# A change to a kernel

A Trainium2 kernel in raw Bass. Each change is traced through the code before it is run; then its result is given, and at the end why.

## The inputs

From the reference program:

~~~python
D_MODEL = 1024
BATCH = 1
SEQ = 512
DEPTH = 1
HEAD_DIM = 64
A_HEADS = 8
DIL_PATTERNS = ((128, 1), (512, 4), (2048, 16))
DIL_BLOCK = 128
B_HEADS = 8
B_KV_HEADS = 2
B_GROUP = B_HEADS // B_KV_HEADS
CMP_LEN = 32
CMP_STRIDE = 16
CMP_HIDDEN = 128
SEL_BLOCK = 64
SEL_TOPN = 16
SEL_Q_CHUNK = 64
CMP_OVERLAP = (1.0, 2.0, 2.0, 2.0, 1.0)
WIN_LEN = 512
WIN_BLOCK = 128
N_BRANCH = 3
REL_BUCKETS = 32
REL_MAX_DIST = 2048
N_HEADS_TOTAL = A_HEADS + B_HEADS
FFN_HIDDEN = ((-(-8 * D_MODEL // 3)) + 255) // 256 * 256
RMS_EPS = 1e-6
A_WIDTH = A_HEADS * HEAD_DIM
B_WIDTH = B_HEADS * HEAD_DIM
KV_WIDTH = B_KV_HEADS * HEAD_DIM
GATE_WIDTH = B_HEADS * N_BRANCH
IN_SPLITS = (A_WIDTH, A_WIDTH, A_WIDTH, B_WIDTH, KV_WIDTH, KV_WIDTH, KV_WIDTH, KV_WIDTH, KV_WIDTH, KV_WIDTH, GATE_WIDTH)
IN_WIDTH = sum(IN_SPLITS)
SCALE = HEAD_DIM ** -0.5
DEPTH_2 = 2
GRID_W = 64
CTX_LEN = 256
AXIS_DIM = HEAD_DIM // 2
ROPE_THETA = 10000.0
EPS = 1e-6
Q_BLOCK = 128
N_MOD = 6
GLA_HEADS = 4
def setup_inputs(seed=0):
    out = dict(first_inputs(seed))
    for name, value in second_inputs(seed + 1).items():
        if name != "x":
            out[name + "_2"] = value
    return out
def setup_inputs(seed=0):
    import zlib
    import numpy as np
    out = dict(_drawn_inputs(seed))
    spreads = {}
    factors = {'norm1_g': 4.904,
     'rel_bias': 3.523,
     'cmp_k_b1': 8.0,
     'cmp_v_b1': 5.941,
     'norm2_g': 3.127,
     'norm_mix_2': 5.705,
     'norm_ffn_2': 3.452,
     'gla_gate_b_2': 4.685,
     'gla_out_norm_2': 8.0,
     'att_q_norm_2': 8.0,
     'att_k_norm_2': 8.0,
     'swa_sink_2': 8.0,
     'swa_q_norm_2': 8.0,
     'swa_k_norm_2': 8.0,
     'router_group_b_2': 7.654,
     'router_expert_b_2': 7.583}
    for name, (base, spread) in spreads.items():
        noise = np.random.default_rng([zlib.crc32(name.encode()), seed]).standard_normal(out[name].shape)
        drawn = base * np.exp(spread * noise) if base else spread * noise
        out[name] = jnp.asarray(drawn.astype(out[name].dtype))
    for name, factor in factors.items():
        out[name] = (out[name] * factor).astype(out[name].dtype)
    return out
~~~

## The kernel

This version passes the check below. Parts that the changes do not touch are left out, as marked.

~~~python
from contextlib import ExitStack
import itertools
import numpy as np
import concourse.bass as bass
from concourse import mybir
F32 = mybir.dt.float32
U8, U32, I32 = mybir.dt.uint8, mybir.dt.uint32, mybir.dt.int32
ALU = mybir.AluOpType
ACT = mybir.ActivationFunctionType
AXX = mybir.AxisListType.X
P = 128
D = 1024
DK = D // P
SEQ, CTX = 512, 256
ST, CT = SEQ // P, CTX // P
NT = ST + CT
# ... lines 17 to 22 left out
KC, VC, KSL, VSL, KW, VW, GL = (2048 + 128 * i for i in range(7))
# ... lines 24 to 27 left out
ROW = 640
# ... lines 29 to 34 left out
NEXP, NGRP, EXH = 16, 4, 256
# ... lines 36 to 41 left out
SLOT = 2048
# ... lines 43 to 88 left out
    def __init__(self, sem):
        self.sem, self.total = sem, 0
    def reserve(self, n):
        base = self.total
        self.total += n
        return base
class Chain:
    def __init__(self, eng, sem):
        self.eng, self.sem, self.n = eng, sem, 0
    def step(self, ins):
        ins.then_inc(self.sem, 1)
        self.n += 1
    def wait(self):
        if self.n:
            self.eng.wait_ge(self.sem, self.n)
class Banks:
    def __init__(self, k, owners, first=0, count=8, lane=0, turn=0):
        self.k, self.owners, self.first, self.count, self.turn = k, owners, first, count, turn
        self.full_sem, self.taken_sems = k.lanes[lane]
        self.full = self.full_sem.reserve(len(owners))
        self.base = {e: self.taken_sems[e].reserve(sum(o == e for o in owners)) for e in ("act", "dve")}
    def bank(self, u):
        return self.k.ps[:, (self.first + (u + self.turn) % self.count) % 8, :]
# ... lines 112 to 114 left out
    def taken(self, eng, v):
        o = self.owners[v]
        eng.wait_ge(self.taken_sems[o].sem, self.base[o] + self.owners[:v + 1].count(o))
# ... lines 118 to 126 left out
    def __init__(self, k):
        self.k = k
    def tensor(self, pe):
        pass
    def vector(self, dve, ch):
        pass
# ... lines 133 to 137 left out
    def __init__(self, k, *parts):
        super().__init__(k)
        self.parts = parts
# ... lines 141 to 143 left out
    def vector(self, dve, ch):
        for s in self.parts:
            s.vector(dve, ch)
# ... lines 147 to 154 left out
class Ring:
    def __init__(self, k):
        self.k, self.loads, self.next = k, [], 0
        self.landed_at, self.count = [], [0] * SLOTS
        self.early, self.behind = set(), {}
# ... lines 160 to 167 left out
    def await_landed(self, pe, n):
        pe.wait_ge(self.k.landed[n % SLOTS], self.landed_at[n])
# ... lines 170 to 186 left out
    def load(self, sp, n):
        for place, src in self.loads[n]:
            sp.dma_start(place(self.slot(n)), src).then_inc(self.k.landed[n % SLOTS], 16)
# ... lines 190 to 198 left out
    src = w[k0 * P:(k0 + kn) * P, c0:c0 + cn].rearrange("(c p) n -> p c n", p=P)
    return k.rg.plan([(lambda s: s[:, 0:kn * cn].rearrange("p (c n) -> p c n", c=kn), src)])
class Linear(Stage):
    def __init__(self, k, lhs, nk, w, width, tiles, take, owners=None, rows=P, norm=None):
        super().__init__(k)
        self.lhs, self.tiles, self.take_fn, self.nk, self.rows = lhs, tiles, take, nk, rows
        self.blocks = []
# ... lines 206 to 210 left out
        self.banks = Banks(k, owners or alternate(n))
        done = lambda eng, i: self.banks.taken(eng, n - len(tiles) + i)
        self.norm = norm(done) if callable(norm) else norm and TileNorm(k, norm, done, 0 if n == 8 else 4, inside=True)
        self.stores = callable(norm)
        self.begun, self.between, self.after = 0, None, None
# ... lines 216 to 218 left out
    def begin(self, pe, tiles):
        self.begun = tiles
        c0, cn, slots = self.blocks[0]
        k0, kn, n = slots[0]
        self.k.rg.await_landed(pe, n)
        w = self.k.rg.slot(n)[:, 0:kn * cn].rearrange("p (c n) -> p c n", c=kn)
        for i, t in enumerate(self.tiles[:tiles]):
            for c in range(kn):
                pe.matmul(self.banks.bank(i)[:, 0:cn], self.lhs(k0 + c, t), w[:, c, :], start=(c == 0), stop=False)
    def tensor(self, pe):
        k, u0 = self.k, 0
        for c0, cn, slots in self.blocks[:-1] if self.norm else self.blocks:
            for si, (k0, kn, n) in enumerate(slots):
                k.rg.await_landed(pe, n)
# ... lines 233 to 275 left out
        for c0, cn, _ in self.blocks:
# ... lines 277 to 285 left out
    def vector(self, dve, ch):
        self._take(dve, "dve", ch)
        if self.norm:
            self.norm.vector(dve, ch)
# ... lines 290 to 293 left out
class DownBySeven(Stage):
# ... lines 295 to 317 left out
        self.norm = norm(self.tile_done)
# ... lines 319 to 348 left out
    def tensor(self, pe):
        k, both = self.k, (0, 1)
        low2, high1, high2 = self.quadrant(1, 0), self.quadrant(0, 1), self.quadrant(1, 1)
        low1 = self.quadrant(0, 0)
        for j in range(3):
            k.rg.await_landed(pe, self.b11[j])
            self.part(pe, "P1", high1, self.loaded(self.b11, j), j, both).then_inc(k.parts_full.sem, 1)
        self.after_sum(pe, ("T1", 2))
        for j in range(3):
            self.part(pe, "P5", self.extra, self.blended(j), j, both, 0 if j else 9).then_inc(k.parts_full.sem, 1)
        self.after_sum(pe, "S2")
        for j in range(3):
# ... lines 361 to 363 left out
            self.part(pe, "P6", high1, self.blended(j), j, both, 1 if j == 2 else 0).then_inc(k.parts_full.sem, 1)
        for j in range(3):
            self.after_sum(pe, ("T4", min(j + 1, 2)))
            self.part(pe, "P4", low2, self.blended(j), j, both, 1 if j < 2 else 0).then_inc(k.parts_full.sem, 1)
        self.after_add(pe, ("P1", 1, "l"))
        for j in range(3):
            self.after_sum(pe, ("T3", min(j + 1, 2)))
            self.part(pe, "P7", low1, self.blended(j), j, both, (5, 1, 0)[j]).then_inc(k.parts_full.sem, 1)
        self.after_add(pe, ("P4", 1, "l"))
        for j in range(3):
            k.rg.await_landed(pe, self.b21_again[j])
            self.part(pe, "P2", high2, self.loaded(self.b21_again, j), j, both).then_inc(k.parts_full.sem, 1)
# ... lines 376 to 387 left out
    def vector(self, dve, ch):
# ... lines 389 to 399 left out
        def first(j):
# ... lines 401 to 476 left out
        self.norm = TileNorm(k, norm, self.tile_done, 0, inside=True)
        self.between, self.after = None, None
# ... lines 479 to 582 left out
def copy(eng, name, out, src, scale=None):
    if name == "act":
        return eng.activation(out, src, ACT.Copy, scale=1.0 if scale is None else scale)
    if scale is None:
        return eng.tensor_copy(out, src)
    return eng.tensor_scalar(out, src, scale, None, ALU.mult)
class Norm(Stage):
    def __init__(self, k, sets, banks=8):
        super().__init__(k)
        self.sets = sets
        self.tiles = [t for ts, _, _ in sets for t in ts]
        self.units = [(i, c) for i in range(len(sets)) for c in range(DK)]
        self.banks = Banks(k, alternate(len(self.units)), 0, banks)
        self.sq = k.norm_squares.reserve(len(self.tiles))
        self.rt = k.norm_roots.reserve(1)
        self.hn = k.norm_rows.reserve(len(self.tiles))
# ... lines 599 to 607 left out
    def vector(self, dve, ch):
# ... lines 609 to 611 left out
        dve.tensor_scalar(k.ss2[:, t0:t1], k.ss[:, t0:t1], 1.0 / D, EPS, ALU.mult, ALU.add).then_inc(k.norm_mean.sem, 1)
# ... lines 613 to 618 left out
    def tensor(self, pe):
        k = self.k
        for u, (i, c) in enumerate(self.units):
            ts = self.sets[i][0]
            if c == 0:
                pe.wait_ge(k.norm_rows.sem, self.hn + self.tiles.index(ts[-1]) + 1)
# ... lines 625 to 628 left out
    def _take(self, eng, name):
        k = self.k
        for u, (i, c) in enumerate(self.units):
            if self.banks.owners[u] != name:
                continue
            ts, gain, shift = self.sets[i]
# ... lines 635 to 644 left out
def norm_stage(k, sets, banks=8):
# ... lines 646 to 648 left out
class TileNorm(Stage):
    def __init__(self, k, sets, ready, first, hn=None, inside=False):
        super().__init__(k)
        self.sets, self.ready = sets, ready
        self.tiles = [t for ts, _, _ in sets for t in ts]
        self.hn = k.HN if hn is None else hn
        self.pairs = [t for ts, _, _ in sets for t in ts[::2]]
        self.behind = {2 * p + 2: [p] for p in range(len(self.pairs) - 1)} if inside else {}
        self.rest = range(len(self.pairs) - 1 if inside else 0, len(self.pairs))
        self.units = [(i, t, c) for i, x in enumerate(sets) for t in x[0][::2] for c in range(0, DK, 2)]
        self.banks = Banks(k, alternate(len(self.units)), first, 4, lane=2)
        n = len(self.tiles)
        self.squares, self.roots, self.rows = k.norm_squares.reserve(n), k.norm_roots.reserve(n), k.norm_rows.reserve(n)
    def scalar(self, act, ch):
        for i in range(len(self.tiles)):
            self.square(act, i)
            for p in self.behind.get(i, ()):
                self.take(act, "act", p)
        for p in self.rest:
            self.take(act, "act", p)
    def square(self, act, i):
        k, t = self.k, self.tiles[i]
        self.ready(act, i)
        act.activation(self.hn[:, t, :], k.X[:, t, :], ACT.Square, accum_out=k.ss[:, t:t + 1]).then_inc(k.norm_squares.sem, 1)
        act.wait_ge(k.norm_squares.sem, self.squares + i + 1)
        act.activation(k.ss2[:, t:t + 1], k.ss[:, t:t + 1], ACT.Sqrt, scale=1.0 / D, bias=k.eps).then_inc(k.norm_roots.sem, 1)
    def tile(self, dve, ch, i):
# ... lines 676 to 679 left out
        dve.tensor_scalar(self.hn[:, t, :], k.X[:, t, :], k.rstd[:, t:t + 1], None, ALU.mult).then_inc(k.norm_rows.sem, 1)
    def vector(self, dve, ch):
        for p in self.rest:
            self.take(dve, "dve", p)
# ... lines 684 to 689 left out
    def turn(self, pe, p):
        k = self.k
        pe.wait_ge(k.norm_rows.sem, self.rows + 2 * p + 2)
        for u in range(4 * p, 4 * p + 4):
            i, t, c = self.units[u]
            self.banks.may_fill(pe, u)
            for j in range(4):
                at = (c + j // 2) * P
                last = pe.transpose(self.banks.bank(u)[:, j * P:(j + 1) * P], self.hn[:, t + j % 2, at:at + P], k.ident[:, :])
            self.banks.filled(last)
    def take(self, eng, name, p):
        k = self.k
        for u in range(4 * p, 4 * p + 4):
# ... lines 703 to 705 left out
            _, gain, shift = self.sets[i]
# ... lines 707 to 717 left out
class SoloNorm(TileNorm):
    def __init__(self, k, sets, ready, first):
        Stage.__init__(self, k)
        self.ready, self.hn = ready, k.HN
        self.tiles = [t for ts, _, _ in sets for t in ts]
        self.scales = [(gain, shift) for ts, gain, shift in sets for _ in ts]
        n = len(self.tiles)
        self.banks = Banks(k, alternate(2 * n), first, 4, lane=2)
        self.squares, self.roots, self.rows = k.norm_squares.reserve(n), k.norm_roots.reserve(n), k.norm_rows.reserve(n)
    def turn(self, pe, i):
        k, t = self.k, self.tiles[i]
        pe.wait_ge(k.norm_rows.sem, self.rows + i + 1)
        for u in (2 * i, 2 * i + 1):
            self.banks.may_fill(pe, u)
            for j in range(4):
                at = (u % 2 * 4 + j) * P
                last = pe.transpose(self.banks.bank(u)[:, j * P:(j + 1) * P], self.hn[:, t, at:at + P], k.ident[:, :])
            self.banks.filled(last)
    def take(self, eng, name, i):
        k, t = self.k, self.tiles[i]
        gain, shift = self.scales[i]
# ... lines 739 to 750 left out
    def taken(self, pe, i):
        self.banks.taken(pe, 2 * i)
        self.banks.taken(pe, 2 * i + 1)
class RowAndTileNorm:
# ... lines 755 to 761 stand in the diff
            else:
                eng.wait_ge(k.row_normed.sem, self.rows + i - 1)
        self.norm = TileNorm(k, sets, ready, 0, hn, inside=True)
        self.behind, self.pairs = {1: [0], 2: [1]}, self.norm.pairs
        self.ctx_landed = ctx_landed
    def scalar(self, act, ch):
# ... lines 768 to 770 left out
        for i in range(ST):
            self.done(act, i)
            act.activation(self.hn[:, i, :], k.X[:, i, :], ACT.Square, accum_out=k.ss[:, i:i + 1]).then_inc(k.row_squares.sem, 1)
            act.wait_ge(k.row_squares.sem, self.squares + i + 1)
            act.activation(k.ss2[:, i:i + 1], k.ss[:, i:i + 1], ACT.Sqrt, scale=1.0 / D, bias=k.eps).then_inc(k.row_roots.sem, 1)
# ... lines 776 to 781 stand in the diff
            self.norm.take(act, "act", p)
# ... lines 783 to 796 left out
    def vector(self, dve, ch):
        self.norm.vector(dve, ch)
    def turn(self, pe, p):
        self.norm.turn(pe, p)
    def tensor(self, pe):
        self.norm.tensor(pe)
    def gpsimd(self, pool):
        k = self.k
# ... lines 805 to 818 stand in the diff
        self.units = units
        self.banks = Banks(k, alternate(len(units)))
    def tensor(self, pe):
        for u, (src, rows, tiles, dst, scale) in enumerate(self.units):
# ... lines 823 to 827 left out
        for u, (src, rows, tiles, dst, scale) in enumerate(self.units):
# ... lines 829 to 831 left out
    def vector(self, dve, ch):
        self._take(dve, "dve")
# ... lines 834 to 836 left out
class PairAttention(Stage):
    def __init__(self, k, packs, width, probs, off_t, sbufs, tbanks, recips, loads=None, side=None, before=0):
        super().__init__(k)
        self.before, self.then = before, None
        self.packs, self.loads, self.sbufs, self.side, self.recips = packs, loads or [], sbufs, side, recips
# ... lines 842 to 848 left out
        turn = 0
# ... lines 850 to 866 left out
        self.wide, self.width = width > 512, width
# ... lines 868 to 880 left out
        self.add = k.packs_added.reserve(sum(not pk["first"] for pk in packs))
# ... lines 882 to 893 left out
    def S(self, i, h):
        n = self.units[i][2]["n"]
        if self.wide:
            both = self.k.ps[:, 0:3, :].rearrange("p b n -> p (b n)")
            return both[:, h * self.width:h * self.width + n]
        return self.k.ps[:, h, 0:n]
    def score_pieces(self, u, h):
        at, out = 0, []
        for kT, kn, q in u["keys"]:
            done = 0
            while done < kn:
                place = at + (h * self.width if self.wide else 512 * h)
# ... lines 906 to 912 left out
        return u.get("tiles") or [(ui, 0, u["n"])]
# ... lines 914 to 976 left out
                for a in range(self.packs[pi]["tiles"]):
# ... lines 978 to 1022 left out
                    m = 2 * self.packs[pi]["tiles"]
# ... lines 1024 to 1033 left out
                act.activation(self.raw(pi), self.split(pi, self.O(self.packs[pi]["tiles"] * P)),
                               ACT.Copy).then_inc(k.out_taken.sem, 1)
# ... lines 1036 to 1089 left out
                    m = self.packs[pi]["tiles"]
# ... lines 1091 to 1107 left out
                self.t.take(r, dve.tensor_tensor(raw, self.split(pi, self.t.bank(r)[:, 0:pk["tiles"] * P]), raw, ALU.mult))
# ... lines 1109 to 1114 left out
                m = 2 * pk["tiles"]
# ... lines 1116 to 1130 left out
                shape = (P, pk["tiles"], 2, 64)
# ... lines 1132 to 1141 left out
        for h, src in enumerate(self.loads[q]):
# ... lines 1143 to 1162 left out
def keep_awake(pe, k, bank, n):
    for _ in range(n):
        pe.matmul(k.ps[:, bank, 0:P], k.ident[:, :], k.ident[:, :], start=True, stop=True)
class Load(Stage):
    def __init__(self, k, pairs):
        super().__init__(k)
        self.pairs = pairs
        self.base = k.small_landed.reserve(16 * len(pairs))
    def gpsimd(self, pool, ch):
        for dst, src in self.pairs:
# ... lines 1173 to 1175 left out
    def __init__(self, k):
        super().__init__(k)
        self.clear = k.step_done.reserve(1)
    def vector(self, dve, ch):
        k = self.k
        dve.memset(k.sc[:, :, :], 0.0).then_inc(k.step_done.sem, 1)
        dve.memset(k.rwflat[:, 2 * DK * 20:], 0.0)
        ch.step(dve.memset(k.modb, 0.0))
        ch.step(dve.memset(k.pick, 0.0))
        ch.wait()
        for x in range(2):
            ch.step(dve.memset(k.pick[:, x, x:x + 1], 1.0))
# ... lines 1188 to 1194 left out
    def __init__(self, k, A, dram, bank, slots, acc, biases):
        self.k, self.A, self.dram, self.bank, self.slots, self.acc, self.biases = k, A, dram, bank, slots, acc, biases
        n = len(self.ROUNDS)
        self.last = [next(h for h in range(self.HOOKS) if 16 * i + 15 in self.steps(h)) for i in range(n)]
        self.landed = [k.mod_landed[s].reserve(16 * len(range(s, n * DK, len(slots)))) for s in range(len(slots))]
        self.bias, self.used = k.mod_bias_landed.reserve(64 * n), k.mods_used.reserve(n * DK)
        self.full, self.added = k.mods_full.reserve(n), k.mods_added.reserve(n)
        self.turned, self.taken = k.mods_turned.reserve(n), k.mods_taken.reserve(n)
        self.stored = k.mods_stored.reserve(16 * 16)
# ... lines 1204 to 1211 left out
        k, A = self.k, self.A
# ... lines 1213 to 1229 left out
        for i, last in enumerate(self.last):
# ... lines 1231 to 1264 left out
        for i, last in enumerate(self.last):
# ... lines 1266 to 1287 left out
        for i, last in enumerate(self.last):
# ... lines 1289 to 1297 left out
    def __init__(self, k, x, sets, pairs):
        super().__init__(k)
        self.x, self.pairs = x, pairs
        self.small = k.small_landed.reserve(16 * len(pairs))
        self.set_eps = k.step_done.reserve(1)
        def ready(eng, i):
            if i == 0:
                eng.wait_ge(k.step_done.sem, self.set_eps + 1)
            eng.wait_ge(k.x_landed_in[i], 16)
        self.norm = TileNorm(k, sets, ready, 0)
# ... lines 1308 to 1310 left out
        for dst, src in self.pairs:
# ... lines 1312 to 1323 left out
    def vector(self, dve, ch):
        dve.memset(self.k.eps, EPS).then_inc(self.k.step_done.sem, 1)
        for i in range(ST):
            self.norm.tile(dve, ch, i)
        self.small_landed(dve)
        for p in range(2):
            self.norm.take(dve, "dve", p)
# ... lines 1331 to 1337 left out
    def __init__(self, k, table, hot, buf):
        super().__init__(k)
        self.table, self.hot, self.buf = table, hot, buf
        self.banks = Banks(k, ["dve"] * 4, 4, 4, lane=2)
        self.units = [(s, c0, min(512, ROW - c0)) for s in range(2) for c0 in (0, 512)]
# ... lines 1343 to 1347 left out
    def vector(self, dve, ch):
        for u, (s, c0, cn) in enumerate(self.units):
            self.banks.await_full(dve, u)
            self.banks.take(u, dve.tensor_copy(self.buf[:, s, c0:c0 + cn], self.banks.bank(u)[0:8, 0:cn]))
class BiasSpread(Stage):
    def __init__(self, k, buf, dram, spread, rows):
        super().__init__(k)
        self.buf, self.dram, self.spread, self.rows = buf, dram, spread, rows
        self.stored = k.small_landed.reserve(16)
# ... lines 1357 to 1363 left out
    def __init__(self, k, A, kraw, vraw):
        super().__init__(k)
        self.raw, self.slots, self.w1 = [kraw, vraw], [], [A["cmp_k_w1"][0], A["cmp_v_w1"][0]]
        self.blk_ready = k.step_done.reserve(2)
        self.hid_full = k.psum_full.reserve(2)
        self.hid_done = k.gates_done.reserve(2)
        self.kc_full = k.psum_full.reserve(2)
        self.blk = [k.cmpblk(i) for i in range(2)]
        self.hid = k.cmphid
# ... lines 1373 to 1410 left out
    def taken(self, dve):
        k = self.k
        dve.wait_ge(k.psum_full.sem, self.kc_full + 1)
        dve.tensor_copy(k.kcmp[:, :], k.ps[:, 4, 0:NCMP])
        dve.wait_ge(k.psum_full.sem, self.kc_full + 2)
        dve.tensor_copy(k.vcmp[0:NCMP, :], k.ps[0:NCMP, 5, 0:2 * HD])
# ... lines 1417 to 1437 left out
        self.banks = Banks(k, owners, 0, 4, lane=1)
# ... lines 1439 to 1447 left out
        for u, (b, kind, at, n, t, _, _) in enumerate(self.units):
# ... lines 1449 to 1472 left out
        b, kind, at, n, t, dst, scale = self.units[u]
# ... lines 1474 to 1511 left out
    def __init__(self, k, zw, parts, tmp, rope):
        super().__init__(k)
        self.zw, self.parts, self.tmp, self.rope = zw, parts, tmp, rope
        self.asked = k.norm_mean.reserve(len(parts))
        self.got = k.norm_roots.reserve(len(parts))
# ... lines 1517 to 1525 left out
    def vector(self, dve, ch):
        k = self.k
        for i in range(len(self.parts)):
            self.vector_part(dve, ch, i)
    def vector_part(self, dve, ch, i, squares=None, table=None):
        k, rope = self.k, self.rope if table is None else table
        z = k.Zb(self.zw)
        for tiles, c0, heads, groups in self.parts[i:i + 1]:
# ... lines 1534 to 1574 left out
class EvenIn(Stage):
# ... lines 1576 to 1579 left out
        self.heads, self.pairs, self.rows_stored = heads, pairs, rows_stored
# ... lines 1581 to 1584 left out
        self.blocks = [(c0, cn, [plan_columns(k, w, k0, 4, c0, cn) for k0 in (0, 4)])
                       for c0, cn in ((EQ, 512), (EK, 256), (GV, 512), (GR, 512))]
# ... lines 1587 to 1638 left out
        last = self.rank_part(pe, 1, n // 2 if self.begun else 0, n, t0)
# ... lines 1640 to 1753 left out
        before = [self.ORDER[d].index(t) for d in range(2)]
# ... lines 1755 to 1758 left out
        for odd in range(2):
# ... lines 1760 to 1775 left out
        for i, (src, dst, ts, scale) in enumerate(self.pairs):
# ... lines 1777 to 1781 left out
    def head_copies(self, act, which):
        for i in which:
            src, dst, ts, scale = self.pairs[i]
# ... lines 1785 to 1789 left out
        self.copied = 0
# ... lines 1791 to 1798 left out
        ch.step(act.activation(k.gE, k.gE, ACT.Exp, scale=-1.0))
# ... lines 1800 to 1845 left out
    def copies(self, act, n):
        z = self.k.Zb(EV_W)
        for x in range(self.copied, self.copied + n):
            b, t = x // NT, x % NT
            c0, cn, _ = self.blocks[b]
# ... lines 1851 to 1996 left out
class Loading(Stage):
    def __init__(self, k, pairs):
        super().__init__(k)
        self.pairs = pairs
        self.base = k.gate_rows.reserve(16 * len(pairs))
    def gpsimd(self, pool, ch):
        for dst, src in self.pairs:
            pool.dma_start(dst, src).then_inc(self.k.gate_rows.sem, 16)
# ... lines 2005 to 2051 stand in the diff
        eng.wait_ge(self.k.rows_stored.sem, self.stored + 16 * self.n)
    def await_spilled(self, eng):
        eng.wait_ge(self.k.spilled.sem, self.spilled + 16 * self.n)
class Router(Stage):
    def __init__(self, k, l, tiles, stores, rows_gate):
        super().__init__(k)
        self.l, self.tiles, self.stores, self.rows_gate = l, tiles, stores, rows_gate
        self.lots = [(0, len(tiles) - 2), (len(tiles) - 2, len(tiles))]
        self.banks = Banks(k, ["act", "dve", "dve"], 0 if len(tiles) == NT else 4, 4)
        self.e = k.step_done.reserve(4)
        self.gate = k.small_landed.reserve(16 * len(rows_gate))
        self.freed = k.places_free.reserve(1)
    def gpsimd(self, pool, ch):
        k = self.k
        self.stores.await_consts(pool)
# ... lines 2067 to 2072 stand in the diff
    def first_logits(self, pe, norm):
        for p in range(len(self.tiles) // 2 - 1):
            norm.pair_taken(pe, p)
        self.logits(pe, 0)
        keep_awake(pe, k=self.k, bank=norm.banks.first + 3, n=9)
    def logits(self, pe, u):
        k, (a, b) = self.k, self.lots[u]
        for x in range(2):
            for j in range(4):
                c = 2 * j + x
                at = (self.l * DK + c) * 20
                last = pe.matmul(self.banks.bank(u)[32 * j:32 * j + 32, 0:(b - a) * P], k.rwflat[:, at:at + 32],
                                 k.HT[:, c, a * P:b * P], start=(x == 0), stop=(x == 1))
        self.banks.filled(last)
    def tensor(self, pe):
        k = self.k
        self.stores.norm.pair_taken(pe, len(self.tiles) // 2 - 1)
        self.logits(pe, 1)
        for u, (a, b) in enumerate(self.lots):
            self.banks.taken(pe, u)
            for i in range(a, b):
# ... lines 2094 to 2100 stand in the diff
        self.banks.await_full(act, 0)
        self.banks.take(0, act.activation(k.rT[:, 0:self.lots[0][1] * P],
                                                 self.banks.bank(0)[:, 0:self.lots[0][1] * P], ACT.Copy))
# ... lines 2104 to 2109 stand in the diff
            ch.step(ins)
            ch.wait()
# ... lines 2112 to 2115 left out
        self.stores.await_consts(dve)
# ... lines 2117 to 2177 left out
class Dispatch(Stage):
    def __init__(self, k, n, router):
        super().__init__(k)
        self.n, self.m, self.router = n, quads_bound(n * P), router
        self.banks = Banks(k, ["dve"] * 5)
        self.hot = k.step_done.reserve(3)
        self.ready = k.lists_ready.reserve(1)
        self.tokens = k.tokens_ready.reserve(1)
        self.gathers = None
    def tensor(self, pe):
        k, n, mo = self.k, self.n, self.k.mo
        self.router.stores.await_consts(pe)
        pe.wait_ge(k.step_done.sem, self.hot + 1)
# ... lines 2191 to 2197 stand in the diff
            last = pe.matmul(self.banks.bank(2)[32 * j:32 * j + 32, 0:P], mo.quad_hot[:, u, :], mo.row_hot[:, u, :],
                             start=(u < 4), stop=(u >= 2 * n - 4))
# ... lines 2200 to 2204 left out
    def gpsimd(self, pool, ch):
        pool.wait_ge(self.k.tokens_ready.sem, self.tokens + 1)
        self.gathers(pool)
    def vector(self, dve, ch):
# ... lines 2209 to 2261 left out
        dve.tensor_copy(k.row_token[:, 0:m], k.row_pair[:, 0:m]).then_inc(k.tokens_ready.sem, 1)
# ... lines 2263 to 2269 left out
class ExpertLoads:
# ... lines 2271 to 2273 left out
        self.router, self.freed, self.lists = router, router.freed, dispatch.ready
# ... lines 2275 to 2281 left out
    def fill(self, sp):
        k = self.k
        for landed in self.raised:
            sp.drain().then_inc(landed, 1)
# ... lines 2286 to 2290 left out
        self.router.stores.await_rows(sp)
        for landed in self.first_gathers:
            sp.wait_ge(landed[0], landed[1] + 16)
# ... lines 2294 to 2309 left out
        for dst, src in self.gates:
            sp.dma_start(dst, src).then_inc(k.gates_landed.sem, 16)
        sp.wait_ge(self.y_full[0], self.y_full[1] + self.m - 1)
        for dst, src in self.back:
            sp.dma_start(dst, src).then_inc(k.tiles_back.sem, 16)
        self.await_stored(sp)
        self.combine.rows_landed(sp, 0)
        for dst, src in self.late_back:
            sp.dma_start(dst, src).then_inc(k.late_tiles_back.sem, 16)
# ... lines 2319 to 2352 left out
        self.m, self.rows, self.y, self.router = dispatch.m, rows, y, router
# ... lines 2354 to 2377 left out
        ps, mo = k.ps, k.mo
# ... lines 2379 to 2421 left out
        e, before = w.expert_of(pe, 0), None
# ... lines 2423 to 2451 left out
        k, mo, ps, w, m = self.k, self.k.mo, self.k.ps, self.w, self.m
# ... lines 2453 to 2596 left out
    def __init__(self, k, tiles, y, out, back):
        super().__init__(k)
        self.back, back.combine = back, self
        self.tiles, self.y, self.out = tiles, y, out
        n = len(tiles)
        self.stored = k.out_stored.reserve(16 * n)
        self.landed = [k.token_landed[i].reserve(32) for i in range(n)]
        self.done = k.both_done.reserve(n)
# ... lines 2605 to 2632 left out
class CombineProject(Stage):
# ... lines 2634 to 2775 left out
    def place(self, u):
        if u < 2 * ST:
            return u // 2, OQ + 512 * (u % 2), 512, 8, 8 * u
        t = u - 2 * ST
        return t, OK_, 256, 2, 8 * 2 * ST + 2 * t
# ... lines 2781 to 2855 left out
    def head_norm(self, dve, ch, u):
        k = self.k
        t, c0, _, heads, at = self.place(u)
# ... lines 2859 to 2931 left out
    def vector(self, dve, ch):
        k = self.k
        for i in range(self.chunks):
            self.gu.await_full(dve, 2 * i + 1)
            self.gu.taken(dve, 2 * i)
            self.gu.take(2 * i + 1, dve.tensor_tensor(self.out(i), self.gu.bank(2 * i + 1)[:, 0:self.n],
                                                      k.silub[:, i % 2, 0:self.n], ALU.mult))
            self.side.vector(dve, ch, i)
def two_blocks(nc, A, C, out, scratch):
    ctx = ExitStack()
    with ctx:
# ... lines 2943 to 2947 left out
        def tally(name):
            return Tally(sem(name))
# ... lines 2950 to 2956 left out
        k.ps = ctx.enter_context(nc.psum_tensor("ps", [P, 8, 512], F32))
# ... lines 2958 to 2996 left out
        T = k.T
# ... lines 2998 to 3065 left out
        k.landed = [sem(f"weights_landed_{i}") for i in range(SLOTS)]
# ... lines 3067 to 3084 left out
        k.gu_landed = [tally(f"gate_up_landed_{i}") for i in range(PLACES)]
        k.down_landed = [tally(f"down_landed_{i}") for i in range(DOWNS)]
        k.gate_copied, k.up_copied, k.down_copied = ({n: tally(f"{w}_copied_by_{n}") for n in ("scalar", "vector")}
                                                     for w in ("first_rows", "last_rows", "down"))
# ... lines 3089 to 3095 stand in the diff
        k.token_landed = [tally(f"token_rows_landed_{i}") for i in range(NT)]
        k.y_stored = tally("y_stored")
        k.out_stored = tally("out_stored")
        k.scores_spilled = tally("scores_spilled")
# ... lines 3100 to 3115 left out
        def bc(ap, n, off=0, parts=P):
            return bass.AP(tensor=ap.tensor, offset=ap.offset + off, ap=[[0, parts], [1, n]])
        table = T[0:33, 10752:10768]
        hot = T[0:33, 9472:9472 + 2 * ROW].rearrange("p (a n) -> p a n", a=2)
        first = [(k.ident[:, :], C["ident"]), (k.gains[:, :, :], A["gains"]), (table, A["table"]), (hot, C["hot"]), (k.cc[:, :, :], A["cc"])]
# ... lines 3121 to 3133 left out
        seq, allt, ctxt = list(range(ST)), list(range(NT)), list(range(ST, NT))
        def cols_of(ts):
            return slice(ts[0] * P, (ts[-1] + 1) * P)
        def gain(i):
# ... lines 3138 to 3150 left out
        def turned(at, dst, scale=None):
# ... lines 3152 to 3154 left out
        blocks = [[turned(KC, rawT[:, 0, :]), turned(VC, rawT[:, 1, :]), turned(KSL, qkT[:, 12, :]), rows(VSL, P)],
# ... lines 3156 to 3161 left out
        projection = InProjection(k, A["w_in"][0], blocks, small, Compress(k, A, rawT[:, 0, :], rawT[:, 1, :]),
# ... lines 3163 to 3178 left out
        packs, loads = [], []
# ... lines 3180 to 3217 left out
        def mod_sets(l, w, both):
# ... lines 3219 to 3223 left out
            sets = [(seq, gcol(0), col(k.mc[:, l], 0, m * DK))]
            return sets + ([(ctxt, gcol(1), col(k.mc[:, l], 1, m * DK))] if both else [])
        away = scratch["away"].rearrange("(t p) n -> p t n", p=P)
# ... lines 3227 to 3243 left out
            return fn
        def gate_loads(l, m, n, to=None):
# ... lines 3246 to 3254 stand in the diff
            projection = head[-1]
            first, late = ([(0, 3), (4, 6)], [(3, 4)]) if l == 0 else ([(0, 2)], [(2, 4)])
            router = Router(k, l, tiles, projection.row_stores, gate_loads(1, 5, 1, mo.rowgate.unsqueeze(1)) if l else [])
            dispatch = Dispatch(k, len(tiles), router)
            projection.between = router.first_logits
# ... lines 3260 to 3278 left out
        for rr in range(4):
            for ts, lo, kt in ((seq, 0, allt), (ctxt, SEQ, ctxt)):
# ... lines 3281 to 3288 left out
                packs.append(dict(units=us, tiles=len(ts), first=True, out=k.HT[:, 4 + rr, cols_of(ts)], gate=None, sink=None))
        even = PairAttention(
            k, packs, 768, T[:, 3840:6912].rearrange("p (b h n) -> p b h n", b=2, h=2), 6912, 1, 4, T[:, 10752:11264])
# ... lines 3292 to 3298 stand in the diff
        oqT = T[:, 0:8 * SEQ].rearrange("p (b n) -> p b n", n=SEQ)
        okT = T[:, 4096:4864]
        moe(0, allt, head, lambda y, w: CombineProject(
            k, y, A["od_w_in_2"][0], (k.hgain[:, 2, :], k.hgain[:, 3, :]), mod_sets(1, 0, True),
            (band, C["band"]), [(oddrope, C["rope"])] + gate_loads(1, 2, 1, oddgate), oddrope, oqT, okT, scale, w.early, w))
        packs = []
        for rr in range(8):
# ... lines 3306 to 3315 left out
            packs.append(dict(units=us, tiles=ST, first=True, out=k.HT[:, rr, 0:SEQ], gate=None,
                              sink=lambda h, rr=rr: k.sink[:, 8 * h + rr:8 * h + rr + 1], sinks=k.sink[:, rr:rr + 9:8]))
        odd = PairAttention(k, packs, 640, T[:, 4864:7424].rearrange("p (b h n) -> p b h n", b=2, h=2), 7424, 1, 4,
# ... lines 3319 to 3325 stand in the diff
        block = ctx.enter_context(nc.Block())
        @block.sync
        def _(sp):
            k.rg.fill(sp)
        @block.tensor
        def _(pe):
# ... lines 3332 to 3335 left out
        def _(dve):
# ... lines 3337 to 3341 left out
        def _(act):
# ... lines 3343 to 3347 left out
        def _(pool):
# ... lines 3349 to 3357 left out
def lay_out(inputs):
# ... lines 3359 to 3372 left out
    both = np.stack([gate, up], 5).transpose(0, 1, 2, 4, 3, 5, 6).reshape(2, NEXP, 2, P, SLOT)
# ... lines 3374 to 3390 left out
def build(nc, inputs):
    arrays, A, C = {}, {}, {}
    for dst, src, tag in ((A, lay_out(inputs), "in"), (C, shape_constants(), "const")):
        for n, v in src.items():
            arrays[f"{tag}_{n}"] = v
            dst[n] = nc.dram_tensor(f"{tag}_{n}", v.shape, mybir.dt.from_np(v.dtype), kind="ExternalInput").ap()
    out = nc.dram_tensor("out_x", (1, SEQ, D), F32, kind="ExternalOutput").ap()
    scratch = {"bias": nc.dram_tensor("bias_rows", (16, ROW), F32, kind="Internal").ap(),
               "spread": nc.dram_tensor("bias_spread", (16, P, ROW), F32, kind="Internal").ap(),
               "h": [nc.dram_tensor(f"moe_rows_{l}", (n * P, D), F32, kind="Internal").ap() for l, n in enumerate((NT, ST))],
               "y": [nc.dram_tensor(f"moe_out_{l}", (quads_bound(n * P), P, D), F32, kind="Internal").ap()
                     for l, n in enumerate((NT, ST))],
               "away": nc.dram_tensor("rows_away", (NT * P, D), F32, kind="Internal").ap(),
               "mods": nc.dram_tensor("mod_rows", (2, 2, 6144), F32, kind="Internal").ap()}
    stages = two_blocks(nc, A, C, out, scratch)
    return arrays, stages
def kernel(**inputs):
# ... lines 3408 to 3410 left out
    arrays, _ = build(nc, inputs)
    r = run_bass_kernel_spmd(nc, [arrays], core_ids=[0])
    return r.results[0]["out_x"]
~~~

## The check

Each version is built for the chip and then run in the instruction-level simulator with its race detector on. The run must end, and the outputs must be finite and agree with the reference within bounds. A version can fail by a data race, a semaphore race, a deadlock, NaN or inf, wrong values, a read of memory that it has not written, or a refusal by the build. The simulator fills memory that was never written with NaN and refuses most reads of bytes that still belong to an earlier tile.

## Change 1, to the kernel above

~~~diff
--- before.py
+++ after.py
@@ -755,7 +755,7 @@
     def __init__(self, k, sets, gain, hn, done, ctx_landed, away, late):
         self.k, self.gain, self.hn, self.done, self.away, self.late = k, gain, hn, done, away, late
         self.squares, self.roots, self.rows = k.row_squares.reserve(ST), k.row_roots.reserve(ST), k.row_normed.reserve(ST)
-        self.stored, self.stored_last = k.small_landed.reserve(16 * (ST + len(late))), k.last_row_stored.reserve(16)
+        self.stored, self.stored_last = k.small_landed.reserve(16 * ST), k.last_row_stored.reserve(16 * (1 + len(late)))
         def ready(eng, i):
             if i < 2:
                 eng.wait_ge(ctx_landed[0].sem, ctx_landed[1])
@@ -776,6 +776,8 @@
             self.norm.square(act, i + 2)
             if i == ST - 1:
                 act.dma_start(self.away[:, i, :], k.X[:, i, :]).then_inc(k.last_row_stored.sem, 16)
+                for dst, src in self.late:
+                    act.dma_start(dst, src).then_inc(k.last_row_stored.sem, 16)
             for p in self.behind.get(i, ()):
                 self.norm.take(act, "act", p)
         for p in self.norm.rest:
@@ -805,14 +807,11 @@
         pool.dma_start(self.away[:, ST:NT, :], k.X[:, ST:NT, :]).then_inc(k.small_landed.sem, 16)
         for i in range(ST):
             pool.wait_ge(k.row_normed.sem, self.rows + i + 1)
-            if i == ST - 1:
-                for dst, src in self.late:
-                    pool.dma_start(dst, src).then_inc(k.small_landed.sem, 16)
             if i < ST - 1:
                 pool.dma_start(self.away[:, i, :], k.X[:, i, :]).then_inc(k.small_landed.sem, 16)
     def rows_stored(self, eng):
-        eng.wait_ge(self.k.small_landed.sem, self.stored + 16 * (ST + len(self.late)))
-        eng.wait_ge(self.k.last_row_stored.sem, self.stored_last + 16)
+        eng.wait_ge(self.k.small_landed.sem, self.stored + 16 * ST)
+        eng.wait_ge(self.k.last_row_stored.sem, self.stored_last + 16 * (1 + len(self.late)))
 class Transposes(Stage):
     def __init__(self, k, units):
         super().__init__(k)
@@ -2005,47 +2004,45 @@
     def vector(self, dve, ch):
         dve.wait_ge(self.k.gate_rows.sem, self.base + 16 * len(self.pairs))
 class RowStores(Stage):
-    def __init__(self, k, l, norm, gain, mods, rows_out, away):
+    FIRST = 4
+    def __init__(self, k, l, norm, rows_out, away):
         super().__init__(k)
         n = len(norm.tiles)
-        self.norm, self.rows_out, self.away, self.l = norm, rows_out, away, l
-        spare = k.Z[:, 4096:4096 + D]
-        both = [(k.Z[:, 11264:11264 + D], k.Z[:, 12288:12288 + D]), (k.T[:, 6144:6144 + D], k.T[:, 7168:7168 + D])]
-        self.sets = both[:len(mods)]
-        self.gain, self.loads = spare, [(spare, gain)]
-        for (g, shift), (shift_row, scale_row) in zip(self.sets, mods):
-            self.loads += [(shift, shift_row), (g, scale_row)]
-        self.landed = k.row_mods_landed.reserve(16 * len(self.loads))
-        self.ready = k.row_gains_ready.reserve(len(self.sets))
+        self.l, self.norm, self.rows_out, self.away = l, norm, rows_out, away
         self.consts = k.small_landed.reserve(64)
         self.stored, self.spilled = k.rows_stored.reserve(16 * n), k.spilled.reserve(16 * n)
+        self.turned, self.copied = k.rows_turned.reserve(2 * n), k.rows_copied.reserve(2 * n)
         self.n = n
     def place(self, i):
         return self.k.Z[:, 5120 + D * i:5120 + D * (i + 1)]
+    def bank(self, u):
+        return self.k.ps[:, 5 + u % 2, :]
+    def turn(self, pe, a, b):
+        k = self.k
+        for u in range(a, b):
+            t = self.norm.tiles[u // 2]
+            if u >= 2:
+                pe.wait_ge(k.rows_copied.sem, self.copied + u - 1)
+            for j in range(4):
+                last = pe.transpose(self.bank(u)[:, j * P:(j + 1) * P], k.HT[:, 4 * (u % 2) + j, t * P:(t + 1) * P], k.ident[:, :])
+            last.then_inc(k.rows_turned.sem, 1)
+    def copy(self, act, a, b):
+        k = self.k
+        for u in range(a, b):
+            act.wait_ge(k.rows_turned.sem, self.turned + u + 1)
+            act.activation(self.place(u // 2)[:, 512 * (u % 2):512 * (u % 2) + 512], self.bank(u), ACT.Copy).then_inc(k.rows_copied.sem, 1)
     def gpsimd(self, pool, ch):
         k, mo = self.k, self.k.mo
-        for dst, src in self.loads:
-            pool.dma_start(dst, src).then_inc(k.row_mods_landed.sem, 16)
         for dst, src in ((mo.iota, k.C["iota"]), (mo.token, k.C["token"]), (mo.before, k.C["before"]), (mo.pace, k.C["pace"][:, self.l, :])):
             pool.dma_start(dst, src).then_inc(k.small_landed.sem, 16)
-        pool.wait_ge(k.row_gains_ready.sem, self.ready + len(self.sets))
         for i, t in enumerate(self.norm.tiles):
-            gain, shift = self.sets[0 if t < ST else 1]
-            row = self.place(i)
             pool.wait_ge(k.norm_rows.sem, self.norm.rows + i + 1)
             pool.dma_start(self.away[:, t, :], k.X[:, t, :]).then_inc(k.spilled.sem, 16)
-            for c in range(0, D, 256):
-                ch.step(pool.tensor_tensor(row[:, c:c + 256], self.norm.hn[:, t, c:c + 256], gain[:, c:c + 256], ALU.mult))
-            ch.wait()
-            for c in range(0, D, 256):
-                ch.step(pool.tensor_tensor(row[:, c:c + 256], row[:, c:c + 256], shift[:, c:c + 256], ALU.add))
-            ch.wait()
-            pool.dma_start(self.rows_out[t * P:(t + 1) * P, :], row).then_inc(k.rows_stored.sem, 16)
-    def vector(self, dve, ch):
-        k = self.k
-        dve.wait_ge(k.row_mods_landed.sem, self.landed + 16 * len(self.loads))
-        for gain, _ in self.sets:
-            dve.scalar_tensor_tensor(gain, gain, 1.0, self.gain, ALU.add, ALU.mult).then_inc(k.row_gains_ready.sem, 1)
+    def store(self, pool):
+        k = self.k
+        for i, t in enumerate(self.norm.tiles):
+            pool.wait_ge(k.rows_copied.sem, self.copied + 2 * i + 2)
+            pool.dma_start(self.rows_out[t * P:(t + 1) * P, :], self.place(i)).then_inc(k.rows_stored.sem, 16)
     def await_consts(self, eng):
         eng.wait_ge(self.k.small_landed.sem, self.consts + 64)
     def await_rows(self, eng):
@@ -2067,6 +2064,7 @@
         self.stores.await_spilled(pool)
         for dst, src in self.rows_gate:
             pool.dma_start(dst, src).then_inc(k.small_landed.sem, 16)
+        self.stores.store(pool)
         self.stores.await_rows(pool)
     def await_gate(self, eng):
         eng.wait_ge(self.k.small_landed.sem, self.gate + 16 * len(self.rows_gate))
@@ -2094,7 +2092,7 @@
                 last = pe.transpose(k.ps[:, 2 + i // 4, i % 4 * P:i % 4 * P + P], k.rT[:, i * P:(i + 1) * P], k.ident[:, :])
         self.banks.filled(last)
         pe.drain().then_inc(k.places_free.sem, 1)
-        keep_awake(pe, k, 7, 16)
+        self.stores.turn(pe, 0, self.stores.FIRST)
     def scalar(self, act, ch):
         k, n = self.k, len(self.tiles)
         preload(act, k, ACT.Exp)
@@ -2104,6 +2102,9 @@
         for i, (to, x) in enumerate(((k.rB, k.rG), (k.rG, k.rE))):
             act.wait_ge(k.step_done.sem, self.e + 2 * i + 1)
             act.activation(to[:, 0:n, :], x[:, 0:n, :], ACT.Exp).then_inc(k.step_done.sem, 1)
+            if i == 0:
+                self.stores.copy(act, 0, 2)
+        self.stores.copy(act, 2, 2 * n)
     def vector(self, dve, ch):
         k, n = self.k, len(self.tiles)
         def do(ins):
@@ -2191,7 +2192,9 @@
         both = mo.either[:, 0:NEXP * n]
         self.banks.filled(pe.matmul(self.banks.bank(0)[:, 0:16 * n], mo.ones, both, start=True, stop=True))
         self.banks.filled(pe.matmul(self.banks.bank(1)[:, 0:16 * n], mo.before, both, start=True, stop=True))
-        keep_awake(pe, k, 7, 28)
+        stores = self.router.stores
+        stores.turn(pe, stores.FIRST, 2 * n)
+        keep_awake(pe, k, 7, 10)
         pe.wait_ge(k.step_done.sem, self.hot + 2)
         for u in range(2 * n):
             j = u % 4
@@ -3089,7 +3092,7 @@
         k.places_free = tally("places_free")
         k.tiles_back, k.late_tiles_back, k.gates_landed = tally("tiles_back"), tally("late_tiles_back"), tally("gates_landed")
         k.spilled = tally("tiles_spilled")
-        k.row_mods_landed, k.row_gains_ready, k.tokens_ready = tally("row_mods_landed"), tally("row_gains_ready"), tally("row_tokens_ready")
+        k.rows_turned, k.rows_copied, k.tokens_ready = tally("rows_turned"), tally("rows_copied"), tally("row_tokens_ready")
         k.moe_sems = {n: tally("moe_" + n) for n in ("x_transposed", "x_out_act", "x_out_dve", "gu_half", "gu_full", "silu_ready", "hid_ready",
                                                      "hid_transposed", "hid_out", "y_full", "y_out_act", "y_out_dve")}
         k.x_landed, k.second_landed = tally("rows_landed"), tally("second_rows_landed")
@@ -3246,9 +3249,8 @@
             return [((k.gatebc if to is None else to)[:, r, :], bc(scratch["mods"], D, (l * 2 + r) * 6144 + m * D)) for r in range(n)]
         k.gate_loads, k.C = gate_loads, C
         k.expertgate = k.ring[:, 1:3, 1024:SLOT]
-        def row_stores(l, projection, sets):
-            mods = [[bc(scratch["mods"], D, (l * 2 + r) * 6144 + m * D) for m in (3, 4)] for r in range(sets)]
-            projection.row_stores = RowStores(k, l, projection.norm, bc(A["norm_ffn_2"], D, D * l), mods, scratch["h"][l], away)
+        def row_stores(l, projection):
+            projection.row_stores = RowStores(k, l, projection.norm, scratch["h"][l], away)
             return projection.row_stores
         def moe(l, tiles, head, combine):
             h, y = scratch["h"][l], scratch["y"][l]
@@ -3292,7 +3294,7 @@
         add(Together(k, Load(k, [(k.X[:, :, :], away)]), even))
         even.then = Linear(k, hT, DK, A["ev_w_out_2"][0], D, allt, gated_take(k.gatebc), ["dve"] * 12,
                            norm=mod_sets(0, 1, True))
-        head = [Loading(k, gate_loads(0, 2, 2)), row_stores(0, even.then, 2), even.then]
+        head = [Loading(k, gate_loads(0, 2, 2)), row_stores(0, even.then), even.then]
         oddgate = k.Z[:, 9920:9920 + D].unsqueeze(1)
         oddrope = k.Z[:, 10944:11456].rearrange("p (t a n) -> p t a n", t=ST, a=2)
         zo = k.Zb(OD_W)
@@ -3319,7 +3321,7 @@
                             k.Z[:, 10944:11456], before=4)
         add(odd)
         odd.then = Linear(k, hT, DK, A["od_w_out_2"][0], D, seq, gated_take(oddgate), ["dve"] * 8, norm=mod_sets(1, 1, False))
-        moe(1, seq, [row_stores(1, odd.then, 1), odd.then], lambda y, w: Combine(k, seq, y, out[0], w))
+        moe(1, seq, [row_stores(1, odd.then), odd.then], lambda y, w: Combine(k, seq, y, out[0], w))
         def meet(eng, i):
             eng.drain().then_inc(k.stage_done, 1)
             eng.wait_ge(k.stage_done, 4 * (i + 1))
~~~

### Trace

1. The hunks, in order.
- Hunks 1 to 3: the `late` DMAs move from the gpsimd queue and `small_landed` to the scalar queue and `last_row_stored`. Reserves and waits change with them.
- `RowStores`: gains, shifts, `row_mods_landed` and `row_gains_ready` go. New are `turn` (PE: `k.HT` to PSUM banks 5 and 6), `copy` (ScalarE: banks to `k.Z` from 5120), `store` (gpsimd DMA to `rows_out`), and tallies `rows_turned` and `rows_copied`, each `2 * n`.
- `Router`: `store` before `await_rows`. `turn(pe, 0, 4)` replaces a `keep_awake`. `copy(act, 0, 2)` follows the first Exp and `copy(act, 2, 2 * n)` the second.
- `Dispatch.tensor`: `turn(pe, 4, 2 * n)`, then a shorter `keep_awake`.
- The rest: tally names, `row_stores` signature and its two calls.

2. Counts for the late DMAs. ST = 4. On `small_landed`, gpsimd issues one context store and rows 0, 1, 2, so 4 × 16 = 64, and the reserve is `16 * ST` = 64. On `last_row_stored`, ScalarE issues one store plus `len(late)` loads, and both the reserve and the wait say `16 * (1 + len(late))`. The DMAs share one semaphore, but the wait is for the full total, so early completions of one cannot satisfy it.

3. Does the scalar queue start `late` too early? The old guard was `row_normed >= rows + 4`. In the new place, at i = 3, `self.norm.square(act, i + 2)` has already called `ready(act, 5)`, which takes the else branch: `eng.wait_ge(k.row_normed.sem, self.rows + i - 1)` = rows + 4. It is the same value, passed by the issuing engine before the DMA. The destinations of `late` are left out, but this guard is no weaker than the old one.

4. `turn` arithmetic. Unit u takes tile u // 2 and chunks 4 * (u % 2) + j. For u = 0 the chunks are 0 to 3, for u = 1 they are 4 to 7. Each transpose is 128×128 and writes columns j*128 to j*128+127, so four fill 512 fp32, exactly one bank. `copy` puts that bank at column 512 * (u % 2) of `place(u // 2)`. Row t, columns 0 to 1023, come out in order. For n = 6 the last is u = 11: tile 5, chunks 4 to 7, place 10240 + 512 to 11264. In layer 1 the last place ends at 9216, below `oddgate` at 9920.

5. Are the values the same as before? The old rows were hn * (1 + scale) * gain + shift. `HT` is written by the norm's `take` with gain and shift from `mod_sets`, and the router logits read it as the normalised input. So the turned rows carry the modulated values, and only rounding may differ.

6. Are all `HT` bytes written before PE reads them? `first_logits` waits for pairs 0 to n/2 − 2, and `Router.tensor` waits `pair_taken(pe, len(self.tiles) // 2 - 1)` before the logits. Both precede `turn` in PE's order, so every pair is covered.

7. Two-bank rotation. u = 0, 1 have no wait. u = 2 writes bank 5 after `rows_copied >= copied + 1`, that is unit 0 copied. u = 3 waits for 2 and u = 11 waits for 10, unit 9, the previous user of bank 6. Increments sit on the last transpose and on the activation itself. The Trainium skill's PSUM page says matmuls complete in program order, so one increment on the last covers the four. ScalarE reads bank 5 while PE writes bank 6, which are different banks.

8. Do other users hold banks 5 and 6? Layer 0: the norm uses banks 4 to 7, all released by step 6's waits. Router logits are in 0 and 1, and its transposes in 2 and 3. Layer 1: the norm uses 0 to 3, but router banks start at 4, so logits unit 1 is in bank 5. The loop `self.banks.taken(pe, u)` for both lots stands before `turn`, so DVE has left bank 5. Unit 2's data go to `k.ps[:, 2 + i // 4]`, not bank 6. Dispatch's five units are banks 0 to 4, and `keep_awake` writes 7. No conflict among these.

9. Deadlock across engines. ScalarE after the first Exp waits `rows_turned >= 2`. PE reaches `turn` after filling the router transposes, which do not need the Exps. PE's units 2 and 3 need copies 0 and 1, which `copy(act, 0, 2)` supplies. ScalarE then does the second Exp, which DVE needs, and only afterwards waits for unit 2 onward. PE in Dispatch waits `hot + 1` from DVE, whose visible needs are the router results and the constants loaded earlier by gpsimd. Unit 4 then needs three copies, which ScalarE gives. Gpsimd waits in `store` inside `Router.gpsimd` until PE's Dispatch work.

10. That last wait spans Router and Dispatch. If `meet` stood between them, the version would hang, since `copy(act, 2, 2 * n)` cannot end before `Dispatch.tensor`. The assembly in `moe` is left out. `projection.between = router.first_logits` and the shared objects fit one combined stage, but no printed line settles it. Dispatch's DVE lines before `hot` are also left out.

11. After Dispatch, can experts reuse banks 5 and 6 or the places before the copies end? `store` waits `copied + 2 * i + 2`, up to 2n, then the rows land, and `await_rows` stands before gpsimd's later work and before SP's gather waits. Expert input therefore follows all copies through the gathers.

12. Is `HT` overwritten too early? `pe.drain().then_inc(k.places_free.sem, 1)` stands before `turn`, and ExpertLoads uses `freed`. Formerly `HT` had its last printed reader, the logits, before this drain; now PE reads `HT` after it. If any early expert place lay in `HT`, a load would race those reads. The list of places is in the omitted lines, so nothing printed shows such an overlap. The later loads are behind `await_rows(sp)`, which does cover `turn`. This stays the main open risk.

13. Removed waits. `row_gains_ready` guarded only the deleted gain and shift buffers. The spill of X keeps `norm_rows >= rows + i + 1`. The old `ch` steps went with their waits. Legality: fp32 transposes into PSUM with `ident`, ScalarE reads PSUM and writes SBUF, and gpsimd touches no PSUM.

14. Weighing. Counts, bank rotation, values and visible cross-engine waits close. The riskiest new access is PE's read of `HT` in Dispatch after `places_free`. Its producers are closed by `pair_taken`, and its later overwriters only partly, by `await_rows(sp)`. The forecast is a pass, with a data race over `HT` as the likeliest failure and a hang second.

Verdict before the run: it passes the check (chance of passing: 64 in 100).

### Result

The version failed with a data race.

~~~text
RaceCondition: Single-core race (core 0)
WRITE(wide) without proper synchronization with prior op READ(wide) which is PE instruction #3316, but this WRITE is only synchronized with PE instructions through #3315. The current op is SDMA packets on HWDGE queue of SP (qSPDynamicHW) engines 0,1,2,3,4,5,6,7,8,9,10,11,12,13,14,15 (#107 on engine 0).
Prior Instruction I-5319 :  PE Matmult out=[dt.float32@ps_set+2560:[[4096, 128], [1, 128]]] in=[dt.float32@ident_set:[[128, 128], [1, 128]], dt.float32@wide_set+12288:[[18432, 128], [1, 128]]] start_tensor_calc=True stop_tensor_calc=True is_transpose=True tile_size=(128, 128) tile_position=(0, 0) 
Current Instruction I-240 :  SP DMACopy wait:S[places_free]>=1 out=[dt.float32@wide_set+12288:[[18432, 128], [1, 2048]]] in=[dt.float32@in_experts_set+2359296:[[2048, 128], [1, 2048]]] queue=qSPDynamicHW mode=Copy oob_is_err=True cce_op=AluOpType.bypass single_packet=False ant_dge_precooked=True  update:S[gate_up_landed_3]+=16
~~~

## Trying a fix

Step 12's open risk is the fault: PE #3316 is `turn`'s first transpose, unit 0 reading `HT` at wide+12288 into bank 5. I-240 waits only for `places_free` >= 1, raised after #3315. The signal must follow both turns; Dispatch issues the last.

~~~diff
--- before.py
+++ after.py
@@ -2092,5 +2092,4 @@
                 last = pe.transpose(k.ps[:, 2 + i // 4, i % 4 * P:i % 4 * P + P], k.rT[:, i * P:(i + 1) * P], k.ident[:, :])
         self.banks.filled(last)
-        pe.drain().then_inc(k.places_free.sem, 1)
         self.stores.turn(pe, 0, self.stores.FIRST)
     def scalar(self, act, ch):
@@ -2195,4 +2194,5 @@
         stores = self.router.stores
         stores.turn(pe, stores.FIRST, 2 * n)
+        pe.drain().then_inc(k.places_free.sem, 1)
         keep_awake(pe, k, 7, 10)
         pe.wait_ge(k.step_done.sem, self.hot + 2)
~~~

The drain now follows all 2 * n transposed units, so SP's early loads over `HT` wait for every read of `HT`. Each layer still increments `places_free` once, against one reserved count. The new risk is a hang if a left-out wait needs `places_free`, or an early expert load, before Dispatch reaches its turns; the printed waits show no such cycle. A race in another left-out place remains possible, so a pass is likely but not certain. Chance of passing: 80 in 100.

The patched version passed the check.

The pass confirms that raising `places_free` after both turns closes the race; the patched version was not run on a chip. The patch cures the fault and keeps the split of `turn`. It gives up letting the early loads over `HT` start before Dispatch's `hot + 1` wait and first two matmuls. The printed lines show no second place to mend.

## Why change 1 failed

The rule is that a signal which frees memory must follow the last read of that memory on the engine that raises it. It comes from the message and from the order of lines in the code. The PSUM page of the Trainium skill adds that a drain waits for the engine to go idle, so it covers earlier instructions only. Before the change, `logits`, the last printed reader of `k.HT`, stood ahead of the drain.

A chip would be harmed too (not run): nothing holds the load back, and the later units wait for copies and for Dispatch, so those that read the overwritten part of `HT` may transpose weights into the stored rows.

The trace in hindsight. Step 12 reached the place and let it go, because "nothing printed shows such an overlap". The forecast then treated a missing address as safety.

The printed code pointed the other way. The signal is called `places_free`, and `ExpertLoads` takes `router.freed`. The increment on this PE drain announces that PE has finished reading something, and the change put new PE reads of `k.HT` behind it, with no other signal to replace it.

`await_rows(sp)` orders only what SP issues after it, so it could not protect the loads released by `places_free`. Step 11 is right for the gathered rows, yet says nothing of weights.

Step 14 then ranked a pass above the race it had described. The hang feared in step 10 did not appear: the patched version still has `turn` in `Dispatch`, and its run ended and passed.

To carry over. When a change adds reads of a buffer on an engine, find every increment on that engine that tells others its memory is free. A new read placed after such a drain is unprotected unless another wait orders the overwriting DMA behind it.
